# A change to a kernel

A Trainium2 kernel in raw Bass. Each change is traced through the code before it is run; then its result is given, and at the end why.

## The inputs

From the reference program:

~~~python
D_MODEL = 1024
BATCH = 1
SEQ = 512
DEPTH = 1
CHUNK = 64
D_MIX = D_MODEL
D_GMLP = D_MIX // 2
GMLP_GROUPS = 4
GMLP_GROUP_DIM = D_GMLP // GMLP_GROUPS
GMLP_BLOCK = 128
D_SB = D_MIX - D_GMLP
SB_HEADS = 8
SB_HEAD_DIM = D_SB // SB_HEADS
SB_QBLOCK = 128
N_EXPERTS = 64
TOP_K = 8
N_GROUPS = 8
TOPK_GROUPS = 4
D_EXPERT = D_MODEL // 4
D_SHARED = D_EXPERT
ROUTED_SCALE = 2.5
EPS = 1e-6
D_IN = 2 * D_GMLP + 3 * D_SB
kernel_name = 'hybrid_gmlp_stickbreak_moe_block'
_drawn_inputs = setup_inputs
def setup_inputs(seed: int = 0) -> dict:
    key = jax.random.key(seed)
    ks = jax.random.split(key, 24)
    n = lambda k, shape, s: jax.random.normal(k, shape, jnp.float32) * s
    L, D, E, F = DEPTH, D_MODEL, N_EXPERTS, D_EXPERT
    return {
        'x': n(ks[0], (BATCH, SEQ, D), 1.0),
        'c': n(ks[1], (BATCH, D), 1.0),
        'w_ada': n(ks[2], (L, D, 6 * D), 0.5 * D ** -0.5),
        'b_ada': n(ks[3], (L, 6 * D), 0.02),
        'g_pre_mix': 1.0 + n(ks[4], (L, D), 0.02),
        'w_in': n(ks[5], (L, D, D_IN), D ** -0.5),
        'ln_sgu_g': 1.0 + n(ks[6], (L, D_GMLP), 0.02),
        'ln_sgu_b': n(ks[7], (L, D_GMLP), 0.02),
        'w_spatial': n(ks[8], (L, GMLP_GROUPS, GMLP_BLOCK, GMLP_BLOCK), GMLP_BLOCK ** -0.5),
        'b_spatial': 1.0 + n(ks[9], (L, GMLP_GROUPS, GMLP_BLOCK), 0.1),
        'g_branch': 1.0 + n(ks[10], (L, D_MIX), 0.02),
        'w_out': n(ks[11], (L, D_MIX, D), D_MIX ** -0.5),
        'g_post_mix': 1.0 + n(ks[12], (L, D), 0.02),
        'g_pre_ffn': 1.0 + n(ks[13], (L, D), 0.02),
        'w_router': n(ks[14], (L, D, E), D ** -0.5),
        'router_bias': n(ks[15], (L, E), 0.01),
        'w_gate': n(ks[16], (L, E, D, F), D ** -0.5),
        'w_up': n(ks[17], (L, E, D, F), D ** -0.5),
        'w_down': n(ks[18], (L, E, F, D), F ** -0.5),
        'ws_gate': n(ks[19], (L, D, D_SHARED), D ** -0.5),
        'ws_up': n(ks[20], (L, D, D_SHARED), D ** -0.5),
        'ws_down': n(ks[21], (L, D_SHARED, D), D_SHARED ** -0.5),
        'g_post_ffn': 1.0 + n(ks[22], (L, D), 0.02),
    }
def setup_inputs(seed=0):
    import zlib
    import numpy as np
    out = dict(_drawn_inputs(seed))
    spreads = {}
    factors = {'g_pre_mix': 3.143,
     'ln_sgu_g': 6.824,
     'ln_sgu_b': 7.047,
     'g_branch': 4.027,
     'g_post_mix': 3.784,
     'g_post_ffn': 8.0}
    for name, (base, spread) in spreads.items():
        noise = np.random.default_rng([zlib.crc32(name.encode()), seed]).standard_normal(out[name].shape)
        drawn = base * np.exp(spread * noise) if base else spread * noise
        out[name] = __import__('jax').numpy.asarray(drawn.astype(out[name].dtype))
    for name, factor in factors.items():
        out[name] = (out[name] * factor).astype(out[name].dtype)
    return out
~~~

## The kernel

This version passes the check below. Parts that the changes do not touch are left out, as marked.

~~~python
from contextlib import ExitStack
import concourse.bass as bass
from concourse import mybir
F32 = mybir.dt.float32
F32R = mybir.dt.float32r
BF16 = mybir.dt.bfloat16
I32 = mybir.dt.int32
U32 = mybir.dt.uint32
ALU = mybir.AluOpType
ACT = mybir.ActivationFunctionType
AX_X = mybir.AxisListType.X
P = 128
D = 1024
T = 512
# ... lines 15 to 20 stand in the diff
HD = 64
CHUNK = 64
E = 64
TOPK = 8
EG = 8
EPG = E // EG
TOPG = 4
F = 256
KF = F // P
SCALE_ROUTED = 2.5
EPS = 1e-6
NEG = -1.0e30
CAP = 40.0
BANK = 512
OVER = TOPK * T // P
COLS = E + OVER + 2
VC = 6
BIG_ROW = 1 << 17
POOL_K = 2
def block_kernel(nc, x, c, w_ada, b_ada, g_pre_mix, w_in, ln_sgu_g, ln_sgu_b, w_spatial, b_spatial,
                 g_branch, w_out, g_post_mix, g_pre_ffn, w_router, router_bias, w_gate, w_up,
                 w_down, ws_gate, ws_up, ws_down, g_post_ffn, out):
    with ExitStack() as ctx:
        def sem(name):
            return ctx.enter_context(nc.semaphore(name))
        base = 16512
        def at(name, shape, dt, off):
            return nc.alloc_sbuf_tensor_at(name, shape, dt, offset=base + off)
        KB = 1024
        raw = at("raw", [P, 2, 3, 2048], F32, 0)
# ... lines 51 to 57 stand in the diff
        lnb = at("lnb", [P, DG], F32, 30 * KB)
        h1hi = at("h1hi", [P, KD, T], F32R, 32 * KB)
        h1lo = at("h1lo", [P, KD, T], F32R, 96 * KB)
        wraw = at("wraw", [P, 2, KH, 512], F32, 48 * KB)
        wphi = at("wphi", [P, 2, KH, 512], F32R, 64 * KB)
        wplo = at("wplo", [P, 2, KH, 512], F32R, 80 * KB)
        h1f = at("h1f", [P, 2, T], F32, 188 * KB)
# ... lines 65 to 71 stand in the diff
        kt = at("kt", [P, 4, T], F32, 120 * KB)
        h2t = at("h2t", [P, KD, T], F32, 120 * KB)
        vv = at("vv", [P, TT, 512], F32, 128 * KB)
        wsd = at("wsd", [P, KF, D], F32, 40 * KB)
        ga1 = at("ga1", [P, D], F32, 136 * KB)
        a2 = at("a2", [P, D], F32, 140 * KB)
        beta = at("beta", [P, 2, 1280], F32, 32 * KB)
        rest = at("rest", [P, 2, 1280], F32, 80 * KB)
        wsgu = at("wsgu", [P, 2, KD, F], F32, 80 * KB)
        xs = at("xs", [P, TT, D], F32, 144 * KB)
# ... lines 82 to 88 stand in the diff
        hthi = at("hthi", [P, KD, P], F32R, 164 * KB)
        htlo = at("htlo", [P, KD, P], F32R, 168 * KB)
        ysb = at("ysb", [P, D], F32, 172 * KB)
        b2 = at("b2", [P, D], F32, 176 * KB)
        ga2 = at("ga2", [P, D], F32, 180 * KB)
        junk = at("junk", [P, D], F32, 184 * KB)
        at_sb = at("at_sb", [P, 2, 1280], F32, 184 * KB)
        scores = at("scores", [P, TT, E], F32, 184 * KB)
        biased = at("biased", [P, TT, E], F32, 185 * KB)
        masked = at("masked", [P, TT, E], F32, 186 * KB)
        picked = at("picked", [P, TT, E], F32, 187 * KB)
        sel = at("sel", [P, TT, E], F32, 188 * KB)
        gates = at("gates", [P, TT, E], F32, 189 * KB)
        posm = at("posm", [P, TT, E], F32, 191 * KB)
        rank = at("rank", [P, TT, E], F32, 192 * KB)
        selb = at("selb", [P, TT, E], BF16, 193 * KB)
        small0 = 194 * KB
        smalls = [small0]
        def small(name, shape, dt):
            n = 1
            for s in shape[1:]:
                n *= s
            n *= 2 if dt == BF16 else 4
            t = at(name, shape, dt, smalls[0])
            smalls[0] += -(-n // 32) * 32
            return t
        posb = small("posb", [P, TT, COLS], F32)
        vtab = small("vtab", [P, TT, COLS, VC], BF16)
# ... lines 117 to 122 stand in the diff
        ones = small("ones", [P, P], F32)
        ustrb = small("ustrb", [P, P], BF16)
        onesb = small("onesb", [P, P], BF16)
        iotab = small("iotab", [P, P], BF16)
        s_onehot = at("s_onehot", [P, TT, P], BF16, 186 * KB)
        sg = small("sg", [P, F], F32)
        act_s = small("act_s", [P, KF, P], F32)
        acthi = at("acthi", [P, KF, P], F32R, 184 * KB)
        actlo = at("actlo", [P, KF, P], F32R, 185 * KB)
        sht = at("sht", [P, 2, KF, P], F32, 136 * KB)
        ysh = at("ysh", [P, 2, D], F32, 72 * KB)
        c_col = small("c_col", [P, KD], F32)
        sc_col = small("sc_col", [P, KD], F32)
        a1c = small("a1c", [P, KD], F32)
        b1c = small("b1c", [P, KD], F32)
        bsc = small("bsc", [P, KD], F32)
        bsh = small("bsh", [P, KD], F32)
# ... lines 140 to 142 left out
        rb = small("rb", [P, E], F32)
# ... lines 144 to 165 left out
        nover = small("nover", [1, 1], I32)
        eid = small("eid", [1, OVER], I32)
        offs = small("offs", [P, OVER], F32)
        pair = small("pair", [P, 2], F32)
        inval = small("inval", [P, 1], F32)
        desti = small("desti", [P, 1], I32)
        idxg = small("idxg", [P, 1], I32)
        idxs = small("idxs", [P, 1], I32)
        vcur = small("vcur", [P, TT, VC], BF16)
        destr = at("destr", [P, COLS], I32, 187 * KB)
        gater = at("gater", [P, COLS], F32, 187 * KB + 512)
        assert base + smalls[0] <= nc.sbuf_usable_end, (base + smalls[0], nc.sbuf_usable_end)
        ps = ctx.enter_context(nc.psum_tensor("ps", [P, 8 * BANK], F32))
        def bank(b, n=1):
            return ps[:, b * BANK:(b + n) * BANK]
        h_rows = nc.dram_tensor("h_rows", [T, D], F32, kind="Internal").ap()
        y_rows = nc.dram_tensor("y_rows", [9 * T, D], F32, kind="Internal").ap()
# ... lines 183 to 196 stand in the diff
        wsd_in = sem("wsd_in")
        wr_in = sem("wr_in")
        const_ok = sem("const_ok")
        pool_step = sem("pool_step")
        v_step = sem("v_step")
        a_step = sem("a_step")
        sc_ok = sem("sc_ok")
        sumsq = sem("sumsq")
        var_ok = sem("var_ok")
        root_ok = sem("root_ok")
        rs_g_ok = sem("rs_g_ok")
        rs_sb_ok = sem("rs_sb_ok")
        z_ok = sem("z_ok")
        acc_ok = sem("acc_ok")
        mod_mm = sem("mod_mm")
        row_ok = sem("row_ok")
        ab_ok = sem("ab_ok")
# ... lines 214 to 282 left out
        at_tr = sem("at_tr")
        acthi_ok = sem("acthi_ok")
        actlo_ok = sem("actlo_ok")
        dn_mm = sem("dn_mm")
        y_ok = sem("y_ok")
        idxs_ok = sem("idxs_ok")
        scattered = sem("scattered")
        v_loop = sem("v_loop")
        y_in = [sem(f"y_in{t}") for t in range(TT)]
        ysum_ok = sem("ysum_ok")
        out_ok = sem("out_ok")
        out_done = sem("out_done")
        ada_v = w_ada.rearrange("(p k) n -> p k n", k=KD)
        win_v = w_in.rearrange("(p k) n -> p k n", k=KD)
        wo_v = w_out.rearrange("(k p) n -> p k n", p=P)
        wg_v = w_gate.rearrange("e (p k) f -> e p (k f)", k=KD)
        wu_v = w_up.rearrange("e (p k) f -> e p (k f)", k=KD)
# ... lines 300 to 305 stand in the diff
        H1_BANK = [0, 1, 2, 3, 4, 5, 6, 4]
        SH_BANK = [3, 0, 1, 3]
        ZOFF = {3: 0, 2: 512, 0: 896, 1: 1024}
        ZW = {t: P * (t + 1) for t in range(TT)}
        AOFF = {j: ZOFF[TT - 1 - j] for j in range(TT)}
        AW = {j: T - P * j for j in range(TT)}
        ST_X, ST_VS, ST_V, ST_G, ST_S, ST_O = range(6)
        def part(tile, slot, piece, c0, c1):
            if isinstance(slot, int):
                return tile[:, slot, piece, c0:c1]
            return tile[:, bass.ds(slot, 1), piece, c0:c1].rearrange("p s f -> p (s f)")
        def pair_out(ac, A, ct):
            ac.wait_ge(o_mm, 2 * ct + 2)
            if ct >= 1:
                ac.wait_ge(ss_mm, ct)
            A(sq[:, :], bank(6), ACT.Square)
            A(mixhi[1][:, ct, :], bank(6), ACT.Copy, scale=gb[:, 4 + ct:5 + ct]).then_inc(o_ev, 1)
        block = ctx.enter_context(nc.Block())
        @block.sync
        def _(sp):
            sp.dma_start(c_col[:, :], c.rearrange("(p k) -> p k", k=KD)).then_inc(c_in, 16)
            for n in range(4 * len(CHUNKS)):
                g, q = CHUNKS[n // 4], n % 4
# ... lines 329 to 344 stand in the diff
            def load(e, slot, sems, before):
                for p_ in range(3):
                    before(p_)
                    load_piece(e, slot, sems, p_)
            def freed(n):
                sp.wait_ge(hi_ok, n)
                sp.wait_ge(lo_dve, n)
                sp.wait_ge(lo_pool, n)
            for t in range(TT):
                if t == TT - 1:
                    sp.wait_ge(wo_mm, TT)
                    for p_ in range(3):
                        load_piece(0, 0, w_in_sem[0], p_)
                    load_piece(1, 1, w_in_sem[1], 0)
                sp.wait_ge(h2_ok, t + 1)
                sp.dma_start(h_rows[t * P:(t + 1) * P, :], h2p[:, t % 2].rearrange("p k q -> p (k q)"))\
                  .then_inc(h2_out[t % 2], 16)
            sp.wait_ge(lg_mm, 1)
            load_piece(1, 1, w_in_sem[1], 1)
            for t in range(TT):
                sp.wait_ge(sdn_ev, t + 1)
                sp.dma_start(y_rows[8 * T + t * P:8 * T + (t + 1) * P, :], ysh[:, t % 2, :])\
                  .then_inc(ysh_out[t % 2], 16)
            load_piece(1, 1, w_in_sem[1], 2)
            with sp.Fori(1, E // 2) as i:
                for s in range(2):
                    load(i * 2 + s, s, w_in_sem[s], lambda p_: freed(i * 6 + (3 * s - 5 + p_)))
            sp.wait_ge(over_ok, 1)
            n = sp.value_load(nover[0:1, 0:1], min_val=0, max_val=OVER)
            with sp.If(n > 0):
                with sp.Fori(0, n) as j:
                    e = sp.value_load(eid[0:1, bass.ds(j, 1)], min_val=0, max_val=E - 1)
                    load(e, 0, wx_in, lambda p_: freed(j * 3 + (3 * (E - 1) + 1 + p_)))
            sp.wait_ge(scattered, n * 16 + 16 * E)
            for t in range(TT):
                if t == 0:
                    sp.wait_ge(ysh_out[0], 16 * TT // 2)
                    sp.wait_ge(ysh_out[1], 16 * TT // 2)
                sp.dma_start(yall[:, t], y_v[t]).then_inc(y_in[t], 16)
            for t in range(TT):
                sp.wait_ge(out_ok, t + 1)
                sp.dma_start(out[t * P:(t + 1) * P, :], xs[:, t, :]).then_inc(out_done, 16)
            sp.wait_ge(out_done, 16 * TT)
        @block.gpsimd
        def _(gp):
# ... lines 390 to 394 left out
            last_row, last_routed = gp.to_reg(T - 1), gp.to_reg(TOPK * T - 1)
# ... lines 396 to 412 left out
            for i in range(PIECES + 1):
                if i < PIECES:
                    if i == 0:
                        gp.wait_ge(ada_used, 6)
                    if i >= 2:
                        gp.wait_ge(wphi_ok, i - 1)
                        gp.wait_ge(wplo_dve, i - 1)
                        gp.wait_ge(wplo_pool, i - 1)
                    g, h = i // 2, i % 2
                    gp.dma_start(wraw[:, i % 2], win_v[:, KH * h:KH * (h + 1), COLG[g]:COLG[g] + 512])\
                      .then_inc(win_in[i % 2], 16)
                if i >= 1:
                    j = i - 1
                    gp.wait_ge(wphi_ok, j + 1)
                    gp.tensor_tensor(wplo[:, j % 2, KH // 2:], wraw[:, j % 2, KH // 2:],
                                     wphi[:, j % 2, KH // 2:].bitcast(F32), ALU.subtract).then_inc(wplo_pool, 1)
            gp.wait_ge(proj_mm, 4 * PIECES)
            then(gp.memset(restart[:, :], 0.0))
            for t in range(TT):
# ... lines 432 to 449 stand in the diff
            gp.dma_start(wsgu[:, 0], ws_gate.rearrange("(p k) f -> p k f", k=KD)).then_inc(wsgu_in, 16)
            gp.dma_start(wsgu[:, 1], ws_up.rearrange("(p k) f -> p k f", k=KD)).then_inc(wsgu_in, 16)
            gp.dma_start(wr[:, :, :], w_router.rearrange("(p k) e -> p k e", k=KD)).then_inc(wr_in, 16)
            gp.wait_ge(h2_ok, 1)
            gp.dma_start(wsd[:, :, :], ws_down.rearrange("(p k) n -> p k n", k=KF)).then_inc(wsd_in, 16)
            gp.memset(posb[:, :, E:COLS], -1.0)
            then(gp.memset(vtab[:, :, :, :], 0.0))
            for t in range(TT):
                then(gp.iota(vtab[:, t, :, 0], [[0, COLS]], base=t * P, channel_multiplier=0,
                             allow_small_or_imprecise_dtypes=True))
                then(gp.iota(vtab[:, t, :, 1], [[0, COLS]], base=1, channel_multiplier=1,
                             allow_small_or_imprecise_dtypes=True))
            gp.sem_inc(const_ok, 1)
            def gather(b):
                gp.wait_ge(idx_ok, b + 1)
                gp.sem_inc(gather_go, 1)
# ... lines 466 to 509 left out
            gp.sem_inc(fill_ok, 1)
            one(3, 1, 1, 2)
            with gp.Fori(2, E // 2) as i:
                for s in range(2):
                    one(i * 2 + s, s, s, 2)
            with gp.If(n > 0):
                with gp.Fori(E, n + E) as b:
                    one(b, b % 2, 0, 2)
            scatter(n + (E - 2))
            scatter(n + (E - 1))
        @block.scalar
        def _(ac):
            A = nc.scalar.activation
            step = [0]
            def then(ins):
                step[0] += 1
                ins.then_inc(a_step, 1)
# ... lines 527 to 532 stand in the diff
            load(wsp[:, :, :], w_spatial.rearrange("g i j -> i g j"))
# ... lines 534 to 547 stand in the diff
            def take_root(st, c0=0, c1=TT):
                roots[0] += 1
                ac.wait_ge(var_ok, roots[0])
                A(root[:, st, c0:c1], var[:, st, c0:c1], ACT.Sqrt).then_inc(root_ok, 1)
            for t in range(TT):
                ac.wait_ge(x_in[t], 16)
                ins = A(junk[:, :], xs[:, t, :], ACT.Square, accum_out=stat[:, ST_X, t:t + 1])
                ins.then_inc(sumsq, 1) if t == TT - 1 else then(ins)
            take_root(ST_X)
            ac.wait_ge(rs_x_ok, 1)
            for t in range(TT):
                A(z1[:, t].rearrange("p k q -> p q k"), xs[:, t, :].rearrange("p (q k) -> p q k", k=KD),
                  ACT.Copy, scale=rs[:, ST_X, t:t + 1]).then_inc(z_ok, 1)
            def piece_high(i):
                ac.wait_ge(win_in[i % 2], 16 * (i // 2 + 1))
                if i >= 2:
                    ac.wait_ge(proj_mm, 4 * (i - 1))
                A(wphi[:, i % 2], wraw[:, i % 2], ACT.Copy).then_inc(wphi_ok, 1)
            ac.wait_ge(ab_ok, 1)
            for k in range(KD):
# ... lines 568 to 570 left out
                A(h1f[:, k % 2], bank(H1_BANK[k]), ACT.Identity, bias=b1c[:, k:k + 1], scale=a1c[:, k:k + 1])\
                    .then_inc(h1_act, 1)
                if k == KH - 1:
                    piece_high(0)
            def evacuate(g):
                for m in range(4):
                    ac.wait_ge(proj_mm, 8 * g + 4 + m + 1)
                    src = bank(m)
                    if g == 0:
                        ins = A(v_sb[:, m, :], src, ACT.Gelu_apprx_tanh, accum_out=stat[:, ST_VS, m:m + 1])
                    elif g == 1:
                        ins = A(u_sb[:, m, :], src, ACT.Gelu_apprx_tanh)
                    elif g == 2:
                        ins = A(qt[:, m, :], src, ACT.Copy, scale=HD ** -0.5)
                    elif g == 3:
                        ins = A(kt[:, m, :], src, ACT.Copy)
                    else:
                        ins = A(vv[:, m, :], src, ACT.Copy)
                    ins.then_inc(proj_ev, 1)
            def gated_out(k):
                ac.wait_ge(og_tr, k + 1)
                A(mixhi[0][:, k, :], bank(4 + k % 2), ACT.Copy, scale=gb[:, k:k + 1]).then_inc(og_ev, 1)
# ... lines 593 to 598 stand in the diff
            for t in range(TT):
                ins = A(junk[:, 0:DG], v_sb[:, t, :], ACT.Square, accum_out=stat[:, ST_V, t:t + 1])
                ins.then_inc(sumsq, 1) if t == TT - 1 else then(ins)
            take_root(ST_V)
            evacuate(1)
            piece_high(5)
            piece_high(6)
            evacuate(2)
            piece_high(7)
            piece_high(8)
            evacuate(3)
            gated_out(0)
            gated_out(1)
            piece_high(9)
            gated_out(2)
            gated_out(3)
            for t in range(TT):
                ins = A(junk[:, 0:DG], u_sb[:, t, :], ACT.Square, accum_out=stat[:, ST_G, t:t + 1])
                ins.then_inc(sumsq, 1) if t == TT - 1 else then(ins)
            take_root(ST_G)
            evacuate(4)
            for h in range(HEADS + 1):
                if h < HEADS:
                    ac.wait_ge(z_mm, h + 1)
                    if h >= 2:
                        ac.wait_ge(att_tr, h - 1)
                    A(beta[:, h % 2], ps[:, 0:1280], ACT.Sigmoid).then_inc(beta_ok, 1)
                    A(rest[:, h % 2], ps[:, 0:1280], ACT.Sigmoid, scale=-1.0).then_inc(beta_ok, 1)
                if h >= 1:
                    g = h - 1
                    ac.wait_ge(att_tr, g + 1)
                    if g >= 2:
                        ac.wait_ge(o_mm, g - 1)
# ... lines 632 to 639 stand in the diff
            pair_out(ac, A, 3)
            take_root(ST_X)
            def shared_silu(t):
                ac.wait_ge(sgu_mm, t + 1)
                if t >= 1:
                    ac.wait_ge(sact_ok, t)
                A(sg[:, :], bank(SH_BANK[t])[:, 0:F], ACT.Silu).then_inc(ssg_ok, 1)
            def shared_evac(t):
                ac.wait_ge(sat_tr, t + 1)
                if t >= 2:
                    ac.wait_ge(sdn_mm, t - 1)
                A(sht[:, t % 2], bank(6)[:, 0:F].rearrange("p (k q) -> p k q", k=KF), ACT.Copy)\
                    .then_inc(sat_ev, 1)
            def shared_rows(t):
                ac.wait_ge(sdn_mm, t + 1)
                if t >= 2:
                    ac.wait_ge(ysh_out[t % 2], 16)
                A(ysh[:, t % 2, :], bank(4, 2), ACT.Copy).then_inc(sdn_ev, 1)
            def high(b, wslot, rslot, piece, landed):
                ac.wait_ge(*landed)
                A(part(whi, wslot, piece, 0, 2048), raw[:, rslot, piece, :], ACT.Copy).then_inc(hi_ok, 1)
            for t in range(TT):
# ... lines 662 to 668 left out
                A(o_sb[:, t % 2, :], pa, ACT.Copy, scale=rs[:, ST_G, t:t + 1]).then_inc(wo_a, 1)
                ac.wait_ge(wo_o, t + 1)
                A(junk[:, :], o_sb[:, t % 2, :], ACT.Square, accum_out=stat[:, ST_S, t:t + 1]).then_inc(sumsq, 1)
                take_root(ST_S, t, t + 1)
                ac.wait_ge(wo_x, t + 1)
                A(junk[:, :], xs[:, t, :], ACT.Square, accum_out=stat[:, ST_O, t:t + 1]).then_inc(sumsq, 1)
# ... lines 675 to 678 left out
                A(h2t[:, :, t * P:(t + 1) * P], pa.rearrange("p (k q) -> p k q", k=KD), ACT.Copy)\
                    .then_inc(h2_ev, 1)
            ac.wait_ge(lg_mm, 1)
            A(scores[:, :, :], ps[:, 2 * BANK:2 * BANK + TT * E].rearrange("p (t e) -> p t e", t=TT),
# ... lines 683 to 696 left out
            def silu(b):
                ac.wait_ge(gu_mm, b + 1)
                A(sg[:, :], bank(2)[:, 0:F], ACT.Silu).then_inc(silu_ok, 1)
            def ht_high(b):
                ac.wait_ge(ht_tr, b + 1)
                A(hthi[:, :, :], bank(0, 2).rearrange("p (k q) -> p k q", k=KD), ACT.Copy).then_inc(hthi_ok, 1)
            def y_out(b):
                ac.wait_ge(scattered, b * 16)
                A(ysb[:, :], bank(4, 2), ACT.Copy).then_inc(y_ok, 1)
            def one(b, wslot, rslot, landed, first):
# ... lines 707 to 709 left out
                if first >= 1:
                    if first == 1:
                        ac.wait_ge(gu_mm, b)
                        A(sg[:, :], bank(2)[:, 0:F], ACT.Silu).then_inc(silu_ok, 1)
# ... lines 714 to 716 left out
                else:
                    ac.wait_ge(ht_tr, 1)
                    A(hthi[:, :, :], bank(0, 2).rearrange("p (k q) -> p k q", k=KD), ACT.Copy)\
# ... lines 720 to 723 left out
                if first == 2:
                    A(ysb[:, :], bank(4, 2), ACT.Copy).then_inc(y_ok, 1)
# ... lines 726 to 746 left out
            for t in range(TT):
                ac.wait_ge(ysum_ok, t + 1)
                A(junk[:, :], yall[:, t, 0, :], ACT.Square, accum_out=stat[:, ST_S, t:t + 1]).then_inc(sumsq, 1)
                take_root(ST_S, t, t + 1)
        @block.tensor
        def _(pe):
# ... lines 753 to 763 left out
            for ch in range(2):
                pe.wait_ge(acc_ok, ch + 1)
                cols = acc[:, ch, :].rearrange("p (q k) -> p k q", k=KD)
                for k in range(KD):
                    ins = mm(ps[:, 7 * BANK + ch * KD + k:7 * BANK + ch * KD + k + 1], cols[:, k, :],
# ... lines 769 to 794 left out
                                st, mv = w[:, m * P:(m + 1) * P], x_
                            else:
                                st, mv = x_[:, m * P:(m + 1) * P], w
                            ins = mm(bank(m), st, mv, start=(h == 0 and k == 0 and n == 0),
                                     stop=(h == 1 and k == KH - 1 and n == 2))
                    ins.then_inc(proj_mm, 1)
            def mix(g):
                if g >= 2:
                    pe.wait_ge(og_ok, g - 1)
                mm(bank(4 + g % 2), wspt[:, g, :], v_sb[:, :, g * P:(g + 1) * P], start=True, stop=True)\
                    .then_inc(mixed_mm, 1)
            def gated_tr(k):
                if k >= 2:
                    pe.wait_ge(og_lo, k - 1)
                for t in range(TT):
                    ins = transpose(bank(4 + k % 2)[:, t * P:(t + 1) * P], u_sb[:, t, k * P:(k + 1) * P])
                ins.then_inc(og_tr, 1)
# ... lines 812 to 818 stand in the diff
            project(2)
            project(3)
            modulation_row(2)
            project(4)
            project(5)
            modulation_row(3)
            pe.wait_ge(wsp_ok, 1)
            pe.wait_ge(vn_ok, 1)
            mix(0)
            mix(1)
            project(6)
            mix(2)
            mix(3)
            project(7)
            modulation_row(4)
            pe.wait_ge(og_ok, GROUPS)
            gated_tr(0)
# ... lines 836 to 866 left out
            def values_mm(h):
# ... lines 868 to 871 left out
                for j in range(TT):
                    ins = mm(bank(6)[r0:r0 + HD, j * P:T], vv[:, j, h * HD:(h + 1) * HD],
# ... lines 874 to 876 left out
            def squares_mm(ct):
                pe.wait_ge(o_ev, ct + 1)
                for t in range(TT):
                    ins = mm(ps[:, 7 * BANK + 4 * t + ct:7 * BANK + 4 * t + ct + 1], sq[:, t * P:(t + 1) * P],
# ... lines 881 to 892 left out
            def out_proj(t):
                b0 = (t % 2) * 4
                if t == 0:
                    pe.wait_ge(wolo_ok, 2 * KD)
# ... lines 897 to 901 left out
                for br in range(2):
                    for hf in range(2):
                        for k in range(4):
                            for n, (m_, w) in enumerate(((mixhi, wohi), (mixhi, wolo), (mixlo, wohi))):
# ... lines 906 to 963 left out
            def wpart(tile, slot, lo, n_, k):
                if n_ == 2:
                    v = tile[:, slot, 0:2, k * F:(k + 1) * F] if isinstance(slot, int) else \
                        tile[:, bass.ds(slot, 1), 0:2, k * F:(k + 1) * F].rearrange("p s g f -> p (s g) f")
                    return v
                return part(tile, slot, 2, k * 512, (k + 1) * 512)
            def gate_up(b, slot):
# ... lines 971 to 973 left out
                for k in range(KD):
                    hi, lo = wpart(whi, slot, 0, 2, k), wpart(wlo, slot, 0, 2, k)
# ... lines 976 to 979 left out
            def down(b, slot, first=False):
# ... lines 981 to 985 left out
                for k in range(KF):
                    for st, w in ((acthi, whi), (acthi, wlo), (actlo, whi)):
                        for hf in range(2):
                            ins = mm(bank(4 + hf), st[:, k, :], wpart(w, slot, 2, 1, 2 * k + hf),
                                     start=(k == 0 and st is acthi and w is whi),
                                     stop=(k == KF - 1 and st is actlo))
# ... lines 992 to 997 left out
            def one(b, slot, prev, first):
                gate_up(b, slot)
# ... lines 1000 to 1060 left out
        def _(v):
# ... lines 1062 to 1068 left out
            vars_ = [0]
            def factor(st, width, c0=0, c1=TT, src=None, wait=True):
                if wait:
                    sums[0] += 1
                    v.wait_ge(sumsq, sums[0])
                vv_, rr, r = var[:, st, c0:c1], root[:, st, c0:c1], rs[:, st, c0:c1]
                V.tensor_scalar(vv_, stat[:, st, c0:c1] if src is None else src, 1.0 / width, EPS,
                                ALU.mult, ALU.add).then_inc(var_ok, 1)
                vars_[0] += 1
                v.wait_ge(root_ok, vars_[0])
                then(V.reciprocal(r, rr))
                then(V.tensor_tensor(nt[:, c0:c1], r, r, ALU.mult))
                then(V.tensor_tensor(nt[:, c0:c1], nt[:, c0:c1], vv_, ALU.mult))
                then(V.tensor_scalar(nt[:, c0:c1], nt[:, c0:c1], -0.5, 1.5, ALU.mult, ALU.add))
                then(V.tensor_tensor(r, r, nt[:, c0:c1], ALU.mult))
            v.wait_ge(sc_ok, 1)
            def weigh_piece(n):
# ... lines 1086 to 1095 stand in the diff
                        ins = V.scalar_tensor_tensor(out=acc[:, ch % 2, :], in0=src, scalar=sc_col[:, k:k + 1],
                                                     in1=acc[:, ch % 2, :], op0=ALU.mult, op1=ALU.add)
                    if r == 0:
                        then(ins)
                    else:
                        ins.then_inc(ada_used, 1)
                        v.wait_ge(ada_used, n + 1)
                if q == 3:
                    v.sem_inc(acc_ok, 1)
            def low_out(br, k, src):
                return V.scalar_tensor_tensor(out=mixlo[br][:, k, :], in0=src,
                                              scalar=gb[:, 4 * br + k:4 * br + k + 1],
                                              in1=mixhi[br][:, k, :].bitcast(F32), op0=ALU.mult, op1=ALU.subtract)
            def gated_low(k):
                v.wait_ge(og_ev, k + 1)
                low_out(0, k, bank(4 + k % 2)).then_inc(og_lo, 1)
            for n in range(8):
                weigh_piece(n)
# ... lines 1114 to 1120 stand in the diff
                                        op0=ALU.add, op1=ALU.add))
            then(V.tensor_tensor(a1c[:, :], a1c[:, :], gpm[:, :], ALU.mult))
            V.tensor_tensor(b1c[:, :], m[:, KD:2 * KD], bsh[:, :], ALU.add).then_inc(ab_ok, 1)
            v.wait_ge(ab_ok, 1)
            def piece_low(i):
                v.wait_ge(wphi_ok, i + 1)
                V.tensor_tensor(wplo[:, i % 2, 0:KH // 2], wraw[:, i % 2, 0:KH // 2],
                                wphi[:, i % 2, 0:KH // 2].bitcast(F32), ALU.subtract).then_inc(wplo_dve, 1)
            for k in range(KD):
                v.wait_ge(h1_act, k + 1)
                then(V.tensor_copy(h1hi[:, k, :], h1f[:, k % 2]))
                V.tensor_tensor(h1lo[:, k, :], h1f[:, k % 2], h1hi[:, k, :].bitcast(F32), ALU.subtract)\
                    .then_inc(h1_dve, 1)
                if k == KH - 1:
                    piece_low(0)
            def mod_row(ch, dst, gain, plus_one):
                v.wait_ge(mod_mm, ch + 1)
                if plus_one:
                    ins = V.scalar_tensor_tensor(out=dst[:, :], in0=bank(6, 2), scalar=1.0, in1=dst[:, :],
                                                 op0=ALU.add, op1=ALU.add)
                else:
                    ins = V.tensor_tensor(dst[:, :], bank(6, 2), dst[:, :], ALU.add)
                if gain:
                    then(ins)
                    v.wait_ge(grow_in, 16 * gain)
                    ins = V.tensor_tensor(dst[:, :], dst[:, :], grow[:, :], ALU.mult)
                ins.then_inc(row_ok, 1)
            def gate(g):
                v.wait_ge(mixed_mm, g + 1)
                V.scalar_tensor_tensor(out=u_sb[:, :, g * P:(g + 1) * P],
                                       in0=bank(4 + g % 2).rearrange("p (t q) -> p t q", t=TT),
                                       scalar=bsp[:, g:g + 1], in1=u_sb[:, :, g * P:(g + 1) * P],
# ... lines 1153 to 1158 stand in the diff
                    mod_row(3, a2, 2, True)
                if i == 9:
                    mod_row(4, b2, 0, False)
                if i == 3:
                    v.wait_ge(proj_ev, 4)
                    then(V.tensor_scalar(nt[:, :], stat[:, ST_VS, :], -1.0 / DG, None, ALU.mult))
                    for t in range(TT):
                        ins = V.tensor_scalar(v_sb[:, t, :], v_sb[:, t, :], nt[:, t:t + 1], None, ALU.add)
                    ins.then_inc(vmean_ok, 1)
                if i == 7:
                    gate(0)
                    gate(1)
                if i == 8:
                    gate(2)
                    gate(3)
                if i == 9:
                    gated_low(0)
# ... lines 1176 to 1183 left out
                if i == 4:
                    factor(ST_V, DG)
                    for t in range(TT):
                        then(V.scalar_tensor_tensor(out=v_sb[:, t, :], in0=v_sb[:, t, :],
                                                    scalar=rs[:, ST_V, t:t + 1], in1=lng[:, :],
                                                    op0=ALU.mult, op1=ALU.mult))
                        ins = V.tensor_tensor(v_sb[:, t, :], v_sb[:, t, :], lnb[:, :], ALU.add)
# ... lines 1191 to 1193 left out
            mod_row(5, ga2, 3, False)
# ... lines 1195 to 1214 left out
            for t in range(TT):
# ... lines 1216 to 1220 left out
                factor(ST_S, D, t, t + 1)
                then(V.scalar_tensor_tensor(out=o, in0=o, scalar=rs[:, ST_S, t:t + 1], in1=ga1[:, :],
                                            op0=ALU.mult, op1=ALU.mult))
                V.tensor_tensor(xs[:, t, :], xs[:, t, :], o, ALU.add).then_inc(wo_x, 1)
                factor(ST_O, D, t, t + 1)
                then(V.scalar_tensor_tensor(out=o, in0=xs[:, t, :], scalar=rs[:, ST_O, t:t + 1], in1=a2[:, :],
# ... lines 1227 to 1230 left out
                V.tensor_tensor(h2p[:, t % 2].rearrange("p k q -> p q k"),
                                o.rearrange("p (q k) -> p q k", k=KD),
                                b2[:, :].rearrange("p (q k) -> p q k", k=KD), ALU.add).then_inc(h2_ok, 1)
# ... lines 1234 to 1242 left out
            then(V.tensor_tensor(biased[:, :, :], scores[:, :, :],
                                 rb[:, :].unsqueeze(1).to_broadcast([P, TT, E]), ALU.add))
# ... lines 1245 to 1289 left out
            then(V.tensor_scalar(rank[:, :, :], rank[:, :, :], float(T), None, ALU.mult))
# ... lines 1291 to 1329 left out
            def onehot(b):
                src = vtab[:, :, b, :] if isinstance(b, int) else \
                    vtab[:, :, bass.ds(b, 1), :].rearrange("p t b v -> p t (b v)")
                V.tensor_copy(vcur[:, :, :], src)
# ... lines 1334 to 1337 left out
            def tables(b):
# ... lines 1339 to 1351 left out
                chained(V.tensor_scalar(idxg[:, :], desti[:, :], (BIG_ROW >> 1) | (T - 1), None, ALU.bitwise_and))
# ... lines 1353 to 1369 left out
            def acts_split(b):
                v.wait_ge(at_tr, b + 1)
                src = bank(3)[:, 0:F].rearrange("p (k q) -> p k q", k=KF)
                V.tensor_copy(acthi[:, :, :], src).then_inc(acthi_ok, 1)
                v.wait_ge(acthi_ok, b + 1)
                V.tensor_tensor(actlo[:, :, :], src, acthi[:, :, :].bitcast(F32), ALU.subtract).then_inc(actlo_ok, 1)
# ... lines 1376 to 1418 left out
            for t in range(TT):
# ... lines 1420 to 1423 left out
                factor(ST_S, D, t, t + 1)
                then(V.scalar_tensor_tensor(out=yall[:, t, 0, :], in0=yall[:, t, 0, :], scalar=rs[:, ST_S, t:t + 1],
                                            in1=ga2[:, :], op0=ALU.mult, op1=ALU.mult))
                V.tensor_tensor(xs[:, t, :], xs[:, t, :], yall[:, t, 0, :], ALU.add).then_inc(out_ok, 1)
_INS = ['x', 'c', 'w_ada', 'b_ada', 'g_pre_mix', 'w_in', 'ln_sgu_g', 'ln_sgu_b', 'w_spatial', 'b_spatial',
        'g_branch', 'w_out', 'g_post_mix', 'g_pre_ffn', 'w_router', 'router_bias', 'w_gate', 'w_up',
        'w_down', 'ws_gate', 'ws_up', 'ws_down', 'g_post_ffn']
def kernel(**inputs):
# ... lines 1432 to 1443 left out
    args.append(nc.dram_tensor("out_0_dram", (T, D), _mybir.dt.float32, kind="ExternalOutput").ap())
    block_kernel(nc, *args)
    r = _run(nc, [arrays], core_ids=[0])
    return r.results[0]["out_0_dram"].reshape(1, T, D)
~~~

## The check

Each version is built for the chip and then run in the instruction-level simulator with its race detector on. The run must end, and the outputs must be finite and agree with the reference within bounds. A version can fail by a data race, a semaphore race, a deadlock, NaN or inf, wrong values, a read of memory that it has not written, or a refusal by the build. The simulator fills memory that was never written with NaN and refuses most reads of bytes that still belong to an earlier tile. The race detector takes semaphore waits and drains, with what follows from them, as order. Queue order serves between TensorE's matmuls and transposes, except in the row-tile case below; on another engine it does not order a compute instruction's write after an earlier compute instruction's read, whatever the distance. It also counts as data races, when nothing orders them, two engines on one PSUM bank and 32-partition quadrant, reads included; two matmuls from different row tiles of one tiling mode into one bank and quadrant; and two Pool instructions in which different Q7 cores both read or both write the same 16 partitions, the cores being counted from each operand's start partition. A wait on an engine's compute instruction covers its earlier compute instructions. Most reads of SBUF or PSUM bytes last written under another tensor's name are refused, padding included.

## Change 1, to the kernel above

~~~diff
--- before.py
+++ after.py
@@ -15,6 +15,7 @@
 TT = T // P
 KD = D // P
 KH = KD // 2
+WO_RING = 3
 DG = 512
 GROUPS = 4
 HEADS = 8
@@ -51,7 +52,8 @@
         whi = at("whi", [P, 2, 3, 2048], F32R, 48 * KB)
         wlo = at("wlo", [P, 2, 3, 2048], F32R, 96 * KB)
         yall = at("yall", [P, TT, 9, D], F32, 0)
-        ada = at("ada", [P, 2, 2, D], F32, 0)
+        ada = [at("ada0", [P, 2, D], F32, 0), at("ada1", [P, 2, D], F32, 8 * KB),
+               at("ada2", [P, 2, D], F32, 136 * KB)]
         acc = at("acc", [P, 2, D], F32, 16 * KB)
         grow = at("grow", [P, D], F32, 24 * KB)
         lng = at("lng", [P, DG], F32, 28 * KB)
@@ -65,7 +67,7 @@
         mixhi = [at("mixghi", [P, 4, T], F32R, 168 * KB),
                  at("mixshi", [P, 4, T], F32R, 96 * KB)]
         mixlo = [at("mixglo", [P, 4, T], F32R, 160 * KB), at("mixslo", [P, 4, T], F32R, 104 * KB)]
-        woraw = at("woraw", [P, 2, 512], F32, 42 * KB)
+        woraw = at("woraw", [P, WO_RING, 512], F32, 42 * KB)
         wohi = at("wohi", [P, KD, D], F32R, 48 * KB)
         wolo = at("wolo", [P, KD, D], F32R, 0)
         qt = at("qt", [P, 4, T], F32, 112 * KB)
@@ -82,7 +84,6 @@
         z1 = at("z1", [P, TT, KD, P], F32, 160 * KB)
         u_sb = at("u_sb", [P, TT, DG], F32, 128 * KB)
         v_sb = at("v_sb", [P, TT, DG], F32, 168 * KB)
-        sq = at("sq", [P, T], F32, 46 * KB)
         o_sb = at("o_sb", [P, 2, D], F32, 32 * KB)
         h2p = at("h2p", [P, 2, KD, P], F32, 112 * KB)
         hg = at("hg", [P, KD, P], F32, 160 * KB)
@@ -117,6 +118,7 @@
         restart = at("restart", [P, 1280], F32, 90 * KB)
         negmask = at("negmask", [P, P], BF16, small0 + 1024)
         wsp = at("wsp", [P, GROUPS, P], F32, small0 + 1280)
+        sq = at("sq", [P, T], F32, small0 + 1280)
         wspt = at("wspt", [P, GROUPS, P], F32, small0 + 3328)
         ident = small("ident", [P, P], F32)
         identb = small("identb", [P, P], BF16)
@@ -183,14 +185,15 @@
         c_in = sem("c_in")
         x_in = [sem(f"x_in{t}") for t in range(TT)]
         vec_in = sem("vec_in")
+        row_in = sem("row_in")
         grow_in = sem("grow_in")
-        ada_in = [sem(f"ada_in{s}") for s in range(2)]
+        ada_in = [sem(f"ada_in{s}") for s in range(3)]
         ada_used = sem("ada_used")
         win_in = [sem(f"win_in{s}") for s in range(2)]
         wphi_ok = sem("wphi_ok")
         wplo_dve = sem("wplo_dve")
         wplo_pool = sem("wplo_pool")
-        wo_in = [sem(f"wo_in{s}") for s in range(2)]
+        wo_in = [sem(f"wo_in{s}") for s in range(WO_RING)]
         wohi_ok = sem("wohi_ok")
         wolo_ok = sem("wolo_ok")
         wsgu_in = sem("wsgu_in")
@@ -300,6 +303,10 @@
         wd_v = w_down.rearrange("e (p k) n -> e p (k n)", k=KF)
         y_v = y_rows.rearrange("(r t p) n -> t p r n", r=9, p=P)
         SC1, SH1, GA1, SC2, SH2, GA2 = 1, 0, 2, 4, 3, 5
+        def ada_slot(n):
+            slots = [m % 3 if m < 9 else m % 2 for m in range(n + 1)]
+            same = [m for m in range(n + 1) if slots[m] == slots[n]]
+            return slots[n], len(same), same[-2] if len(same) > 1 else None
         CHUNKS = [SC1, SH1, GA1, SC2, SH2, GA2]
         COLG = [DG, 0, 2 * DG, 2 * DG + 512, 2 * DG + 1024]
         PIECES = 2 * len(COLG)
@@ -329,16 +336,17 @@
                 if n == 2:
                     for t in range(TT):
                         sp.dma_start(xs[:, t, :], x[t * P:(t + 1) * P, :]).then_inc(x_in[t], 16)
-                if n >= 2:
-                    sp.wait_ge(ada_used, n - 1)
+                slot, _, before = ada_slot(n)
+                if before is not None:
+                    sp.wait_ge(ada_used, before + 1)
                 if n == 16:
                     sp.wait_ge(row_ok, 1)
                     sp.dma_start(grow[:, :], g_pre_ffn.partition_broadcast(P)).then_inc(grow_in, 16)
                 if n == 21:
                     sp.wait_ge(row_ok, 2)
                     sp.dma_start(grow[:, :], g_post_ffn.partition_broadcast(P)).then_inc(grow_in, 16)
-                sp.dma_start(ada[:, n % 2, :, :], ada_v[:, 2 * q:2 * q + 2, g * D:(g + 1) * D])\
-                  .then_inc(ada_in[n % 2], 16)
+                sp.dma_start(ada[slot][:, :, :], ada_v[:, 2 * q:2 * q + 2, g * D:(g + 1) * D])\
+                  .then_inc(ada_in[slot], 16)
             def load_piece(e, slot, sems, p_):
                 sp.dma_start(raw[:, slot, p_, :], (wg_v, wu_v, wd_v)[p_][bass.ds(e, 1)].rearrange("e p f -> p (e f)"))\
                   .then_inc(sems[p_], 16)
@@ -432,18 +440,18 @@
                 ins = gp.memset(restart[:, ZOFF[t] + ZW[t] - 1:ZOFF[t] + ZW[t]], 1.0)
             ins.then_inc(restart_ok, 1)
             gp.wait_ge(row_ok, 4)
-            for n in range(2 * KD + 1):
+            for n in range(2 * KD + WO_RING - 1):
                 if n < 2 * KD:
-                    if n >= 2:
-                        gp.wait_ge(wohi_ok, n - 1)
-                        gp.wait_ge(wolo_ok, n - 1)
-                    gp.dma_start(woraw[:, n % 2], wo_v[:, n // 2, (n % 2) * 512:(n % 2 + 1) * 512])\
-                      .then_inc(wo_in[n % 2], 16)
-                if n >= 1:
-                    j = n - 1
+                    if n >= WO_RING:
+                        gp.wait_ge(wohi_ok, n - WO_RING + 1)
+                        gp.wait_ge(wolo_ok, n - WO_RING + 1)
+                    gp.dma_start(woraw[:, n % WO_RING], wo_v[:, n // 2, (n % 2) * 512:(n % 2 + 1) * 512])\
+                      .then_inc(wo_in[n % WO_RING], 16)
+                if n >= WO_RING - 1:
+                    j = n - WO_RING + 1
                     gp.wait_ge(wohi_ok, j + 1)
                     cols = slice((j % 2) * 512, (j % 2 + 1) * 512)
-                    gp.tensor_tensor(wolo[:, j // 2, cols], woraw[:, j % 2], wohi[:, j // 2, cols].bitcast(F32),
+                    gp.tensor_tensor(wolo[:, j // 2, cols], woraw[:, j % WO_RING], wohi[:, j // 2, cols].bitcast(F32),
                                      ALU.subtract).then_inc(wolo_ok, 1)
             gp.wait_ge(o_mm, HEADS)
             gp.wait_ge(a_ok, HEADS)
@@ -527,6 +535,8 @@
                 ac.wait_ge(a_step, step[0])
             def load(dst, src):
                 ac.dma_start(dst, src).then_inc(vec_in, 16)
+            def load_row(dst, src):
+                ac.dma_start(dst, src).then_inc(row_in, 16)
             load(bsc[:, :], b_ada[SC1 * D:(SC1 + 1) * D].rearrange("(p k) -> p k", k=KD))
             load(bsh[:, :], b_ada[SH1 * D:(SH1 + 1) * D].rearrange("(p k) -> p k", k=KD))
             load(gpm[:, :], g_pre_mix.rearrange("(p k) -> p k", k=KD))
@@ -534,14 +544,6 @@
             with nc.allow_non_contiguous_dma(reason="two short vectors by column"):
                 load(gb[:, :], g_branch.rearrange("(k p) -> p k", p=P))
                 load(bsp[:, :], b_spatial.rearrange("g i -> i g"))
-            load(lng[:, :], ln_sgu_g.partition_broadcast(P))
-            load(lnb[:, :], ln_sgu_b.partition_broadcast(P))
-            load(ga1[:, :], b_ada[GA1 * D:(GA1 + 1) * D].partition_broadcast(P))
-            load(a2[:, :], b_ada[SC2 * D:(SC2 + 1) * D].partition_broadcast(P))
-            load(b2[:, :], b_ada[SH2 * D:(SH2 + 1) * D].partition_broadcast(P))
-            load(ga2[:, :], b_ada[GA2 * D:(GA2 + 1) * D].partition_broadcast(P))
-            load(rb[:, :], router_bias.partition_broadcast(P))
-            ac.dma_start(grow[:, :], g_post_mix.partition_broadcast(P)).then_inc(grow_in, 16)
             ac.wait_ge(c_in, 16)
             A(sc_col[:, :], c_col[:, :], ACT.Silu).then_inc(sc_ok, 1)
             roots = [0]
@@ -593,6 +595,15 @@
             piece_high(1)
             piece_high(2)
             evacuate(0)
+            ac.wait_ge(ada_used, 9)
+            load_row(lng[:, :], ln_sgu_g.partition_broadcast(P))
+            load_row(lnb[:, :], ln_sgu_b.partition_broadcast(P))
+            load_row(ga1[:, :], b_ada[GA1 * D:(GA1 + 1) * D].partition_broadcast(P))
+            load_row(a2[:, :], b_ada[SC2 * D:(SC2 + 1) * D].partition_broadcast(P))
+            load_row(b2[:, :], b_ada[SH2 * D:(SH2 + 1) * D].partition_broadcast(P))
+            load_row(ga2[:, :], b_ada[GA2 * D:(GA2 + 1) * D].partition_broadcast(P))
+            load_row(rb[:, :], router_bias.partition_broadcast(P))
+            ac.dma_start(grow[:, :], g_post_mix.partition_broadcast(P)).then_inc(grow_in, 16)
             piece_high(3)
             piece_high(4)
             ac.wait_ge(vmean_ok, 1)
@@ -632,8 +643,8 @@
                     A(at_sb[:, g % 2, :], ps[:, 3 * BANK:3 * BANK + 1280], ACT.Copy).then_inc(a_ok, 1)
                 if h < HEADS:
                     for n in (2 * h, 2 * h + 1):
-                        ac.wait_ge(wo_in[n % 2], 16 * (n // 2 + 1))
-                        A(wohi[:, n // 2, (n % 2) * 512:(n % 2 + 1) * 512], woraw[:, n % 2], ACT.Copy)\
+                        ac.wait_ge(wo_in[n % WO_RING], 16 * (n // WO_RING + 1))
+                        A(wohi[:, n // 2, (n % 2) * 512:(n % 2 + 1) * 512], woraw[:, n % WO_RING], ACT.Copy)\
                             .then_inc(wohi_ok, 1)
                 if h >= 3 and h % 2 == 1:
                     pair_out(ac, A, (h - 3) // 2)
@@ -812,7 +823,7 @@
             project(0)
             project(1)
             pe.wait_ge(h1_act, KD)
-            pe.wait_ge(vec_in, 16 * 13)
+            pe.wait_ge(vec_in, 16 * 6)
             for g in range(GROUPS):
                 ins = transpose(bank(4)[:, g * P:(g + 1) * P], wsp[:, g, :])
             ins.then_inc(wsp_tr, 1)
@@ -1086,10 +1097,11 @@
                 ch, q = n // 4, n % 4
                 if q == 0 and ch >= 2:
                     v.wait_ge(mod_mm, ch - 1)
-                v.wait_ge(ada_in[n % 2], 16 * (n // 2 + 1))
+                slot, count, _ = ada_slot(n)
+                v.wait_ge(ada_in[slot], 16 * count)
                 for r in range(2):
                     k = 2 * q + r
-                    src = ada[:, n % 2, r, :]
+                    src = ada[slot][:, r, :]
                     if k == 0:
                         ins = V.tensor_scalar(acc[:, ch % 2, :], src, sc_col[:, 0:1], None, ALU.mult)
                     else:
@@ -1114,7 +1126,7 @@
                 if n == 2:
                     factor(ST_X, D)
                     v.sem_inc(rs_x_ok, 1)
-            v.wait_ge(vec_in, 16 * 13)
+            v.wait_ge(vec_in, 16 * 6)
             v.wait_ge(mod_mm, 2)
             m = ps[:, 7 * BANK:7 * BANK + 2 * KD]
             then(V.scalar_tensor_tensor(out=a1c[:, :], in0=m[:, 0:KD], scalar=1.0, in1=bsc[:, :],
@@ -1153,6 +1165,8 @@
                                        op0=ALU.add, op1=ALU.mult).then_inc(og_ok, 1)
             piece_low(1)
             for i in range(2, PIECES):
+                if i == 4:
+                    v.wait_ge(row_in, 16 * 7)
                 if i == 5:
                     mod_row(2, ga1, 1, False)
                 if i == 7:
~~~

### Trace

1. The hunks, in order.
 - `WO_RING = 3` is added.
 - `ada` becomes three buffers at 0, 8 KB and 136 KB.
 - `woraw` grows from 2 to 3 slots at 42 KB.
 - `sq` moves from 46 KB to `small0 + 1280`.
 - `row_in` is new; `ada_in` and `wo_in` get three semaphores each.
 - `ada_slot(n)` is added. The SP loads and `weigh_piece` use its slot, count and `before`.
 - The Pool `woraw` loop is re-indexed by `WO_RING`.
 - Seven row loads and the first `grow` load move on ACT to after `evacuate(0)`, behind `ac.wait_ge(ada_used, 9)`.
 - The ACT `wohi` copies use the ring of three.
 - The `vec_in` waits on PE and DVE drop from 13 to 6 loads, and DVE gains `v.wait_ge(row_in, 16 * 7)` at `i == 4`.

2. `ada_slot` by hand. For n = 0..8 the slots are 0,1,2,0,1,2,0,1,2. For n = 9, 10, 11, 12 they are 1,0,1,0, and so on to n = 23, slot 1. At n = 3, `before` is 0 and SP waits `ada_used >= 1`. At n = 8, `before` is 5 (wait 6). At n = 9 the earlier slot-1 user is 7 (wait 8); at n = 10 the earlier slot-0 user is 6 (wait 7). At n = 23 it is 21 (wait 22). DVE's counts are 3 for n = 8 (48), 4 for n = 9 (members 1,4,7,9; 64) and 4 for n = 10 (0,3,6,10). Each reload follows consumption of the same slot, so one DMA at most is in flight per `ada_in` semaphore. The Trainium skill's DMA page asks for one semaphore per in-flight slot, and this keeps it.

3. Who else holds 136–144 KB? `ada2` is 2 x 1024 x 4 = 8 KB, exactly `ga1` plus `a2`. `u_sb` and `vv` end at 136 KB and `xs` starts at 144 KB; `wlo`, `sht` and `yall` come much later. The last slot-2 piece is n = 8. Does the `ga1` load overwrite it too soon? ACT first waits `ada_used >= 9`, and the r = 1 instruction of piece 8 posts that ninth increment. The r = 0 read is earlier on DVE and so is covered. SP's DMA of piece 8 had completed, since DVE waited `ada_in[2] >= 48`. Closed.

4. Does the new ACT wait deadlock? After `evacuate(0)`, ACT stops until piece 8 is weighed, and `piece_high(3)` stands behind that wait. DVE does pieces 0..7 before the `ab_ok` block; the calls for 8..23 are in left-out lines of the `for i in range(2, PIECES)` loop. There are 16 pieces over 8 trips, and `mod_row(2)` at `i == 5` needs 8..11, `mod_row(3)` at 7 needs 12..15, and `mod_row(4)` at 9 needs 16..19. Two per trip from i = 2 fits every one, putting piece 8 in trip 2. The deciding calls are left out; nothing printed contradicts that placement.

5. With that placement, what can block trip 2? `piece_low(2)` needs `wphi_ok >= 3`, posted by `piece_high(2)`, ahead of the ACT wait. `piece_high(2)` needs `proj_mm >= 4`, from project(0). Weighing piece 8 needs `mod_mm >= 1`, and DVE already waited for 2. SP's load of piece 8 needs only `ada_used >= 6`. `evacuate(0)` needs `proj_mm` up to 8, hence pieces 0 and 1, split before the loop. Trip 3's `proj_ev >= 4` comes from `evacuate(0)`, also ahead of the wait. Then ACT issues the rows, and DVE's `row_in` wait at i = 4 is met. No cycle shows.

6. Are the moved rows ready for their readers? `vec_in` now receives bsc, bsh, gpm, wsp, gb and bsp: six loads, 96. The old 13 was these six plus the seven rows, so both counts agree with the code. `row_in` gets 7 x 16 = 112 and is waited in full. `lng` and `lnb` are read in `factor(ST_V)`'s block of trip 4, after that wait; `ga1`, `a2`, `b2`, `ga2` first in `mod_row` at i = 5 and later; `rb` in routing. DVE is the engine in each printed reader.

7. `grow` is still loaded by ACT first, and `mod_row(2)` waits `grow_in >= 16`. SP's second load waits `row_ok >= 1`, posted by that `mod_row`, so the increments on `grow_in` cannot mix. `b2`, `ga2`, `lng` and `lnb` occupied their bytes from the start before, and loading them later adds no neighbour among the printed tensors: `v_sb` and `z1` end at 176 KB.

8. `woraw` is 3 x 512 x 4 = 6 KB, 42–48 KB. `beta` ends at 42 KB and `h1hi` covers 32–48 KB, whose PE reads Pool has waited out with `proj_mm >= 4 * PIECES`. The old `sq` left 46 KB. `wsd` at 40 KB is loaded after `h2_ok >= 1`.

9. The Pool loop runs n = 0..17. At n = 0 and 1 only DMAs issue. At n = 2 slot 2 loads and j = 0 is split. At n = 3, slot 0 is refilled after `wohi_ok >= 1` and `wolo_ok >= 1`, both for piece 0, and j = 0 was issued one trip earlier. At n = 15 the waits are 13, covering piece 12 of slot 0. At n = 16 and 17 only j = 14 and 15 remain. ACT waits `wo_in[n % 3]` at 16 * (n // 3 + 1): n = 15 gives 96, the sixth load of slot 0. `wolo_ok` ends at 16 = `2 * KD`, as PE expects.

10. `sq` covers small0 + 1280 to + 3328, the bytes of `wsp`. `negmask` ends at 1280 and `wspt` begins at 3328. Is `wsp` still being read when `pair_out` writes `sq`? ACT waits `o_mm >= 2`, and those PE values matmuls follow the `wsp` transposes in PE order; the Trainium skill's TensorE page says matmuls complete in program order. `sq` is written in full before `squares_mm` reads it, on `o_ev`, and reuse waits `ss_mm`.

11. Underneath lie also `posb` (0–1568) and `vtab` (1568–6272). Their Pool memsets come after `gp.wait_ge(h2_ok, 1)`. Does that follow the last read of `sq`? ACT's `take_root(ST_X)` after `pair_out(3)` precedes the first `wo_a`, and it needs a DVE variance from the squares in bank 7. The exact `ss_mm` wait is in left-out lines, but that dataflow puts `squares_mm(3)` before `h2_ok`. DVE's writes of `posb` columns 0..E come in routing, later still.

12. Weighing: the riskiest new access is the `ga1`/`a2` DMA over `ada2`, closed by `ac.wait_ge(ada_used, 9)`. The remaining doubt is where `weigh_piece(8)` sits among unseen lines, and the spacing of `mod_row` calls points to trip 2. The expectation is that the version passes.

Verdict before the run: it passes the check (chance of passing: 88 in 100).

### Result

The version passed the check.

## Why change 1 passed

A near version deadlocked:

~~~text
DeadlockException: Deadlock detected!
simulate(): machine quiescent with 7 timeline(s) still parked — deadlock:
  Core 0: ACT waits for DVE, DVE waits for ACT.
  The program has branches, so an instruction said to be still to come may never run.
  Core 0: ACT is stuck at I-880 (DMACopy, kernel.py:539): ada_used (Sem111) is 8 and must be >= 9. DVE I-3236 (TensorScalarPtr, kernel.py:1108) would add 1, but comes 3 instructions after I-3231, where DVE is stuck; 15 more instructions would add to it.
[cut]
~~~

From that version to this one:

~~~diff
--- before.py
+++ after.py
@@ -594,4 +594,6 @@
                 A(mixhi[0][:, k, :], bank(4 + k % 2), ACT.Copy, scale=gb[:, k:k + 1]).then_inc(og_ev, 1)
             piece_high(1)
+            piece_high(2)
+            evacuate(0)
             ac.wait_ge(ada_used, 9)
             load_row(lng[:, :], ln_sgu_g.partition_broadcast(P))
@@ -603,6 +605,4 @@
             load_row(rb[:, :], router_bias.partition_broadcast(P))
             ac.dma_start(grow[:, :], g_post_mix.partition_broadcast(P)).then_inc(grow_in, 16)
-            piece_high(2)
-            evacuate(0)
             piece_high(3)
             piece_high(4)
~~~

The easiest place to break is the new `ac.wait_ge(ada_used, 9)`. It keeps the `ga1` and `a2` row loads off `ada2` until DVE has weighed piece 8, but it also stops everything behind it on ACT. In the passing version `piece_high(2)` and `evacuate(0)` stand ahead of it. `piece_high(2)` posts the third `wphi_ok`, which `piece_low(2)` awaits; `evacuate(0)` posts the four `proj_ev` that trip 3 awaits. Neither waits for piece 8: both wait on earlier PE work, and `piece_high(2)` also on its Pool load (`win_in`), so DVE can reach piece 8 and post the ninth `ada_used`.

The near version has both calls after the row loads. Its message shows ACT stuck with `ada_used` at 8, needing 9, and DVE stuck at I-3231, three instructions before I-3236, which would add the ninth. DVE waits for ACT. The cut message does not name DVE's wait; likely it is `piece_low(2)` needing `wphi_ok >= 3`, since `piece_high(2)` sits behind ACT's wait. The sixteen increments left (I-3236 and fifteen more) match pieces 8 to 23. The deciding rule, from code and message: ACT must issue what DVE needs to reach piece 8 before ACT waits for piece 8.

On a chip. No chip run of this version is shown, and a pass in the simulator leaves that open.

The trace in hindsight. The forecast was right. Step 5 decided it: it placed `piece_high(2)` and `evacuate(0)` ahead of ACT's wait and found DVE's needs met. Recounted: slot 2 takes pieces 2, 5 and 8, so 48; `vec_in` takes six loads and `row_in` seven; `woraw` fills 42 to 48 KB; the Pool loop makes 18 trips. Step 4 guessed that piece 8 falls in trip 2, because the calls are left out; the near run's sixteen increments still to come agree with pieces 8 to 23 remaining, and the pass settles that no deadlock arises. Step 11 also leaned on an unprinted `ss_mm` wait; the pass clears that order in the simulator.

To carry over. When loads are moved behind a wait on another engine's progress, check that every signal that engine needs to reach that point is issued ahead of the wait on the waiting engine's queue.
